# A change to a kernel

A Trainium2 kernel in raw Bass. Each change is traced through the code before it is run; then its result is given, and at the end why.

## The inputs

From the reference program:

~~~python
D_MODEL = 2048
BATCH = 1
SEQ = 512
DEPTH = 1
DEC_BATCH = 8
DEC_SEQ = 8
PAST_LEN = 512
PAGE_SIZE = 128
H_RET = 8
DK_RET = 128
DV_RET = 256
RET_CHUNK = 128
H_SB = 8
D_SB = 128
SB_BLOCK = 128
SB_BIAS_INIT = -8.0
ROPE_BASE = 10000.0
EPS_RMS = 1e-6
EPS_GN = 1e-5
W_RET_QK = H_RET * DK_RET
W_RET_V = H_RET * DV_RET
W_SB = H_SB * D_SB
SPLITS = (W_RET_QK, W_RET_QK, W_RET_V, W_RET_V, W_SB, W_SB, W_SB, W_SB, D_MODEL, D_MODEL)
IN_COLS = 2 * W_RET_QK + 2 * W_RET_V + 4 * W_SB + 2 * D_MODEL
kernel_name = 'retention_stickbreaking_gated_hybrid_step'
_drawn_inputs = setup_inputs
def setup_inputs(seed: int = 0) -> dict:
    key = jax.random.key(seed)
    ks = jax.random.split(key, 14)
    n_pages = PAST_LEN // PAGE_SIZE
    n_used = DEC_BATCH * n_pages
    n_pool = n_used + n_used // 4
    f32 = jnp.float32
    x_prompt = jax.random.normal(ks[0], (BATCH, SEQ, D_MODEL), f32)
    x_sample = jax.random.normal(ks[1], (DEC_BATCH, DEC_SEQ, D_MODEL), f32)
    state_ret = 0.5 * jax.random.normal(ks[2], (DEPTH, DEC_BATCH, H_RET, DK_RET, DV_RET), f32)
    cache_sb_k = jax.random.normal(ks[3], (DEPTH, n_pool, PAGE_SIZE, H_SB, D_SB), f32)
    cache_sb_v = jax.random.normal(ks[4], (DEPTH, n_pool, PAGE_SIZE, H_SB, D_SB), f32)
    page_table = jax.random.permutation(ks[5], n_pool)[:n_used].reshape(DEC_BATCH, n_pages).astype(jnp.int32)
    norm_gain = 1.0 + 0.01 * jax.random.normal(ks[6], (DEPTH, D_MODEL), f32)
    w_in = jax.random.normal(ks[7], (DEPTH, D_MODEL, IN_COLS), f32) * D_MODEL ** -0.5
    sb_bias = SB_BIAS_INIT + 0.1 * jax.random.normal(ks[13], (DEPTH, H_SB), f32)
    ret_gn_gain = 1.0 + 0.01 * jax.random.normal(ks[8], (DEPTH, W_RET_V), f32)
    w_ret_proj = jax.random.normal(ks[9], (DEPTH, W_RET_V, D_MODEL), f32) * W_RET_V ** -0.5
    w_sb_proj = jax.random.normal(ks[10], (DEPTH, W_SB, D_MODEL), f32) * W_SB ** -0.5
    w_out = jax.random.normal(ks[11], (DEPTH, D_MODEL, D_MODEL), f32) * D_MODEL ** -0.5
    final_norm_gain = 1.0 + 0.01 * jax.random.normal(ks[12], (D_MODEL,), f32)
    return {'x_prompt': x_prompt, 'x_sample': x_sample, 'state_ret': state_ret,
            'cache_sb_k': cache_sb_k, 'cache_sb_v': cache_sb_v, 'page_table': page_table,
            'norm_gain': norm_gain, 'w_in': w_in, 'sb_bias': sb_bias, 'ret_gn_gain': ret_gn_gain,
            'w_ret_proj': w_ret_proj, 'w_sb_proj': w_sb_proj, 'w_out': w_out,
            'final_norm_gain': final_norm_gain}
def setup_inputs(seed=0):
    import zlib
    import numpy as np
    out = dict(_drawn_inputs(seed))
    spreads = {}
    factors = {'cache_sb_k': 8.0,
     'cache_sb_v': 8.0,
     'norm_gain': 3.785,
     'sb_bias': 8.0,
     'ret_gn_gain': 8.0,
     'w_sb_proj': 8.0,
     'final_norm_gain': 5.807}
    for name, (base, spread) in spreads.items():
        noise = np.random.default_rng([zlib.crc32(name.encode()), seed]).standard_normal(out[name].shape)
        drawn = base * np.exp(spread * noise) if base else spread * noise
        out[name] = __import__('jax').numpy.asarray(drawn.astype(out[name].dtype))
    for name, factor in factors.items():
        out[name] = (out[name] * factor).astype(out[name].dtype)
    return out
~~~

## The kernel

This version passes the check below. Parts that the changes do not touch are left out, as marked.

~~~python
from contextlib import ExitStack
import numpy as np
import concourse.bass as bass
from concourse import mybir
F32 = mybir.dt.float32
F32R = mybir.dt.float32r
I32 = mybir.dt.int32
ALU = mybir.AluOpType
ACT = mybir.ActivationFunctionType
P = 128
D_MODEL = 2048
SEQ = 512
NB, TS = 8, 8
NS = NB * TS
T = SEQ + NS
# ... lines 16 to 25 left out
EPS_RMS, EPS_GN = 1e-6, 1e-5
# ... lines 27 to 35 left out
_PAIR = dict(a11_in=16, a21_in=16, a22_in=16, a12_in=16, sum_made=4, hi_made=7, lo_made=7, prod=7, comb=7, p1_copied=1)
# ... lines 37 to 40 left out
PER_SB = {k: 2 * v for k, v in _PAIR.items()} | dict(
    z_act0=6, z_act1=1, z_act2=1, z_act3=5, z_dve1=5, z_dve2=5, z_dve3=4, z_read0=6, z_read1=6, z_read2=6, z_read3=9,
    qs=1, zq_ready=2, o_ev=1, lh_done=4, ll_done=3, w_ln=4, l_raw=3, l_ready=3, x_raw=3, x_ready=3, a_ready=4,
    kn=2, vn=2, s_masked=2, ls_low=1, k_out=32, v_out=32, br=1, b_out=16, gate_raw=1, ln_made=1, sig_made=1,
    **{f"k_in{b}": 64 for b in range(8)}, **{f"v_in{b}": 64 for b in range(8)})
PER_PSB = per(4, act0=2, act1=2, m_ready=4, m_out0=32, m_out1=32)
PER_RET = {k: 3 * v for k, v in _PAIR.items()} | dict(
    z_act0=1, z_dve0=5, z_dve1=3, z_act1=2, z_dve2=3, z_act2=1, z_dve3=3, z_read0=6, z_read1=5, z_read2=4, z_read3=3, stat=3,
    on=6, kd=1, qd=1, p_ready=1, km=1, s_ready=1, st_in0=64, st_in1=64, st_new=4, st_out0=64, st_out1=64, r_ready=1, r_out=16,
    rvn=2, rot=1, tab_in=16, tab_used=1, gain_in=16, gain_used=1, s_out=16, gate_raw=1, ln_made=1, sig_made=1, ks_made=1, swapped=2)
# ... lines 51 to 70 left out
    def past(self, name, k):
        v = self.value(name) + k
        if not (isinstance(v, int) and v <= 0):
            self.eng.wait_ge(self.sems[name], v)
# ... lines 75 to 81 left out
        _, _, each, before = self.loop
# ... lines 83 to 87 left out
def build(nc, x_prompt, x_sample, state_ret, cache_k, cache_v, page_table, norm_gain, w_in, sb_bias, gn_gain,
# ... lines 89 to 91 left out
    with ctx:
# ... lines 93 to 96 left out
        S = {n: ctx.enter_context(nc.semaphore(n)) for n in names}
# ... lines 98 to 105 left out
        XH, _ = sb("XH", [P, KT, T], F32R)
        XL, _ = sb("XL", [P, KT, T], F32R)
        t_at = top[0]
        TH, tl_at = sb("TH", [P, 3, 8, HALF], F32R)
        TL, _ = sb("TL", [P, 3, 8, HALF], F32R)
        raw_at = top[0]
        RAW, _ = sb("RAW", [P, 5, 8, P])
        HI, _ = sb("HI", [P, 3, 8, P], F32R)
        LO, _ = sb("LO", [P, 3, 8, P], F32R)
        IDENT, _ = sb("IDENT", [P, P])
        SBB, _ = sb("SBB", [P, H])
        BIAS, _ = sb("BIAS", [P, 1])
        PT, _ = sb("PT", [1, NB * PAGES], I32)
        SSQ, _ = sb("SSQ", [P, 8])
        RSTD, _ = sb("RSTD", [P, 8])
        ws = top[0]
        XN, _ = sb("XN", [P, 5, D_MODEL], at=t_at)
        JUNK, _ = sb("JUNK", [P, D_MODEL], at=raw_at + 2 * 4096)
        QK_, at = sb("QK_", [P, 2, T], at=ws)
        VG, at = sb("VG", [P, 2, T], at=at)
        KN, _ = sb("KN", [P, 5, P], at=at)
        GS_T, _ = sb("GS_T", [P, 2, T], at=at)
        LH, at = sb("LH", [P, ZS0], F32R, at=at)
        NGB, _ = sb("NGB", [P, D_MODEL], at=at)
        RLR, _ = sb("RLR", [P, 8, T], at=at)
        RLB, _ = sb("RLB", [P, 8, T], F32R, at=at)
        KV, at = sb("KV", [P, NB, 4 * P], at=at)
        UO, _ = sb("UO", [P, 2, P], at=at)
        OV, _ = sb("OV", [P, 2, P], at=at)
        ZQ, at = sb("ZQ", [P, 4 * P], at=at)
        RHB, _ = sb("RHB", [P, 8, T], F32R, at=at)
        T1R, _ = sb("T1R", [P, 8, HALF], at=at)
        NGR, _ = sb("NGR", [1, D_MODEL], at=at)
        ZZ, at = sb("ZZ", [P, ZW + 24], at=at)
        LO_, _ = sb("LO_", [P, ZS0], F32R, at=at)
# ... lines 141 to 149 left out
        TLR, _ = sb("TLR", [P, 3, 8, HALF], at=tl_at)
# ... lines 151 to 155 left out
        RTT, _ = sb("RTT", [P, 2, T], at=at)
# ... lines 157 to 162 left out
        RVT, _ = sb("RVT", [P, 2, T], at=at)
# ... lines 164 to 168 left out
        KD, _ = sb("KD", [P, 4, P], at=at)
        VREP, _ = sb("VREP", [P, 2, 2, 4, 4, TS], at=at)
        VHI, _ = sb("VHI", [P, 2, DV], F32R, at=at + 2048)
        VALL, _ = sb("VALL", [P, 2, DV], at=at + 4096)
# ... lines 173 to 175 left out
        KREP, _ = sb("KREP", [P, 2, 4, 4, TS], at=at)
# ... lines 177 to 202 left out
        GT, _ = sb("GT", [P, 2, T], at=t_at + 50688)
# ... lines 204 to 227 left out
        def _(sp):
# ... lines 229 to 344 left out
            gates_out(d_gs, 0, QK_, 0)
# ... lines 346 to 360 left out
            for k in range(2, 4):
                weights(w_sb[0], k * P, 0)
                if k == 3:
                    gates_out(d_gs, 4, QK_, 0)
# ... lines 365 to 550 left out
        def _(pe):
# ... lines 552 to 623 left out
            def product(n, oper=OPER, hook=None):
                xh, xl = oper[n]
                to, w = BANK[INTO[n]], SLOT[n]
                if n == 0:
                    t.past("comb", -2)
                if n == 2:
                    t.past("comb", -1)
                if n == 3:
                    t.past("comb", 0)
                if n == 4:
                    t.past("p1_copied", 1)
                if n == 5:
                    t.past("comb", 2)
                if n == 6:
                    t.past("comb", 4)
# ... lines 639 to 651 left out
            def pair(after, oper=OPER, hook=None):
# ... lines 653 to 657 left out
                t.skip("comb", 7)
# ... lines 659 to 690 left out
            def sb_attention(q):
                if q == 0:
                    pe.wait_ge(S["h0_ev"], 2)
                    for g, blocks in enumerate(((0,), (1,), (2, 3))):
                        t.room(f"z_read{g}")
                        for j in blocks:
                            o, n = BLK[j]
                            c = o - SEG[g][0]
                            mm = pe.matmul(Z[g][:, c:c + n], QK_[:, 1, j * P:(j + 1) * P], QK_[:, 0, j * P:SEQ],
# ... lines 700 to 702 left out
                    pe.matmul(Z[3][0:NS, 0:NS], QK_[:, 1, SEQ:T], QK_[:, 0, SEQ:T], start=True, stop=True)\
# ... lines 704 to 708 left out
                if q == 1:
                    pe.wait_ge(S["h0_ev"], 4)
                    t.past("comb", 0)
# ... lines 712 to 739 left out
                if q == 9:
                    t.take("a_ready", 3)
                    t.take("vn", 2)
                    t.room("z_read2")
                    for j, (o, n) in enumerate(BLK):
                        mm = pe.matmul(Z[2][:, SEQ - n:SEQ], VN[:, j, :], ZZ[:, o:o + n], start=j == 0, stop=j == 3)
                    mm.then_inc(S["z_dve2"], 1)
                if q == 9:
                    t.take("ls_low")
                    t.skip("lh_done")
                    t.room("z_read3")
                    for m, part in ((0, 0), (1, 0), (1, 512), (0, 512)):
                        mm = pe.matmul(Z[3][:, 64 * m:320], MATSR[:, m, :], LO_[:, part + 192 * (1 - m):part + 512 - 256 * m],
                                       start=m == 0 and part == 0, stop=m == 0 and part == 512)
                    mm.then_inc(S["z_dve3"], 1)
                if q == 11:
                    t.take("a_ready")
                    t.room("z_read3")
                    for g in range(2):
                        for c in range(PAGES + 1):
                            for j in range(4):
                                b = 4 * g + j
                                if c == 0:
                                    t.take(f"v_in{b}", 64)
                                a0 = (ZS0 + c * NS if c < PAGES else ZN0) + b * TS
                                mm = pe.matmul(Z[3][32 * j:32 * j + 32, g * P:(g + 1) * P], ZZ[:, a0:a0 + 32],
                                               KV[:, b, c * P:(c + 1) * P] if c < PAGES else VN[:, 4, :],
                                               start=c == 0, stop=c == PAGES)
                    mm.then_inc(S["z_dve3"], 1)
                if q == 12:
                    t.take("o_ev")
                    t.room("z_read3")
                    for g in range(2):
                        mm = transpose(Z[3][:, g * P:(g + 1) * P], OV[:, g, :])
                    mm.then_inc(S["z_dve3"], 1)
            def new_keys():
                t.room("z_read0")
                for j in range(4):
                    mm = transpose(Z[0][:, j * P:(j + 1) * P], QK_[:, 1, j * P:(j + 1) * P])
                mm.then_inc(S["z_act0"], 1)
                t.room("z_read1")
                t.settle()
                transpose(Z[1][0:NS, 0:P], QK_[:, 1, SEQ:T]).then_inc(S["z_dve1"], 1)
            def sb_head(first, new):
                for u in range(2):
                    def after(n):
                        if first and u == 0 and n in (0, 2):
# ... lines 787 to 796 stand in the diff
            first_tile()
            for q in range(4, 16):
                quarter(XH, XL, q % 4 * 4, q % 4 == 0, q % 4 == 3, "act")
                if q == 9:
                    pe.wait_ge(S["h0_ev"], 2)
                    new_keys()
            t.reach("acc_read0")
            sb_head(True, True)
            with pe.Fori(2, H) as i:
                t.enter(i, 2, PER_SB)
                sb_head(False, True)
                t.leave(H - 2)
            sb_head(False, False)
            pair(nothing)
            t.past("comb", -2)
            slot[0] += 2
            for q in range(2):
                pe.wait_ge(S["lows_made"], 6 + 2 * q)
                quarter(RHB, RLB, 4 * q, q == 0, q == 1, "act")
            t.past("comb", 0)
            for p in range(3):
                unit(RHB, RLB, 0, "act", units=1)
            with pe.Fori(1, 4) as i:
                t.enter(i, 1, PER_PSB)
                for p in range(4):
                    unit(RHB, RLB, 0, "act", units=1)
                t.leave(3)
            def chunk_outputs(g):
                if g == 0:
                    t.take("p_ready")
                    t.take("qd")
                    t.take("s_ready")
                t.room(f"z_read{g}")
                for c in (2 * g, 2 * g + 1):
                    o = Z[g][:, (c % 2) * DV:(c % 2 + 1) * DV]
                    mm = pe.matmul(o, PR[:, c, :], RVN[:, c, :], start=True, stop=c == 0)
                    if c:
                        mm = pe.matmul(o, QD[:, c - 1, :], SP_[:, c - 1, :], start=False, stop=True)
                mm.then_inc(S[f"z_dve{g}"], 1)
            def sample_rows(g):
                t.take("st_in0", 32)
                t.take("st_in1", 32)
                if g == 0:
                    t.take("km")
                    t.room("z_read3")
                out = Z[3][:, g * DV:(g + 1) * DV]
                for m in range(2):
                    pe.matmul(out, POP[:, m, g, :, :].rearrange("p b n -> p (b n)"), VOP[:, m, :], start=m == 0, stop=False)
                for j in range(4):
                    b = 4 * g + j
                    mm = pe.matmul(out[32 * j:32 * j + 32, :], QM[:, b * TS:b * TS + 32], ST[:, j // 2, j % 2, :],
                                   start=False, stop=True)
                if g == 1:
                    mm.then_inc(S["z_dve3"], 1)
            def sample_states(g):
                t.room("z_read2")
                t.room("z_read0")
                for k in range(2):
                    for j, z in ((2 * g, 2), (2 * g + 1, 0)):
                        mm = pe.matmul(Z[z][:, k * DV:(k + 1) * DV], KOP[32 * j:32 * j + 32, k, :],
                                       VOP[32 * j:32 * j + 32, k, :], start=True, stop=True)
                        if k == 1:
                            mm.then_inc(S[f"z_dve{z}"], 1)
            def normed_back(g):
                if g == 0:
                    t.take("on", 4)
                t.room(f"z_read{g}")
                for c in range(4):
# ... lines 865 to 878 stand in the diff
                    t.settle()
                    for q in range(4):
                        mm = transpose(Z[3][:, q * P:(q + 1) * P], ON[:, 4 + q // 2, q % 2 * P:(q % 2 + 1) * P])
                    mm.then_inc(S["z_dve3"], 1)
            def values_by_token():
                t.past("comb", 0)
                for g, z in ((0, 2), (1, 1)):
                    t.room(f"z_read{z}")
                    for c in range(4):
                        mm = transpose(Z[z][:, c * P:(c + 1) * P], RVT[:, g, c * P:(c + 1) * P])
                    mm.then_inc(S[f"z_act{z}"], 1)
            def sample_values():
                t.skip("swapped")
                t.take("swapped")
                t.room("z_read0")
                for q in range(4):
                    mm = transpose(Z[0][:, q * P:(q + 1) * P],
                                   VREP[:, q % 2, q // 2, :, :, :].rearrange("p b c n -> p (b c n)"))
                mm.then_inc(S["z_act0"], 1)
            def query_key():
                t.take("rot")
                t.room("z_read0")
                for c in range(4):
                    mm = pe.matmul(Z[0][:, c * P:(c + 1) * P], RQK[:, 1, c * P:(c + 1) * P],
                                   RQK[:, 0, c * P:(c + 1) * P], start=True, stop=True)
                mm.then_inc(S["z_dve0"], 1)
                t.room("z_read1")
                for c in range(4):
                    mm = transpose(Z[1][:, c * P:(c + 1) * P], RQK[:, 1, c * P:(c + 1) * P])
                mm.then_inc(S["z_act1"], 1)
                t.room("z_read3")
                t.settle()
                keys = [KREP[:, g, :, :, :].rearrange("p b c n -> p (b c n)") for g in range(2)]
                queries = RQK[:, 0, SEQ:T].rearrange("p (b m n) -> p m b n", b=4, m=2)
                for g in range(2):
                    pe.matmul(Z[3][:, g * 32:(g + 1) * 32].rearrange("p (b n) -> p b n", b=4), keys[g],
                              queries[:, g, :, :], start=True, stop=True)
                for g in range(2):
                    mm = transpose(Z[3][:, (1 + g) * P:(2 + g) * P], keys[g])
                mm.then_inc(S["z_dve3"], 1)
            def chunk_states():
                t.take("kd")
                t.take("rvn", 2)
                for z, cc in ((1, (0, 1)), (2, (2, 3))):
                    t.room(f"z_read{z}")
                    for c in cc:
                        mm = pe.matmul(Z[z][:, (c % 2) * DV:(c % 2 + 1) * DV], KD[:, c, :], RVN[:, c, :],
# ... lines 926 to 956 left out
            t.past("comb", -2)
# ... lines 958 to 960 left out
            t.past("comb", 0)
# ... lines 962 to 970 left out
            def back(k, src):
                t.past("comb", 0)
# ... lines 973 to 1009 left out
            for pos, n in enumerate(LAST):
                xh, xl = OPER_M[n]
                to, w = BANK[0 if pos == 6 else INTO[n]], SLOT[pos]
                if pos == 0:
                    t.past("comb", -2)
                if pos == 2:
                    t.past("comb", -1)
                if pos == 3:
                    t.past("p1_copied", 1)
                if pos == 4:
                    t.past("comb", 2)
                if pos == 6:
                    t.past("comb", 3)
# ... lines 1023 to 1026 left out
                if pos == 5:
                    t.past("comb", 4)
# ... lines 1029 to 1035 left out
            t.past("comb", 7)
            rows_back(1)
        @block.scalar
        def _(act):
# ... lines 1040 to 1051 left out
            for n in range(6):
                if n < 5:
# ... lines 1054 to 1057 left out
                    act.activation(RSTD[0:rows, n:n + 1], SSQ[0:rows, n:n + 1], ACT.Ln, scale=1.0 / D_MODEL,
                                   bias=EPS_RMS)
                    act.drain()
                    act.activation(RSTD[0:rows, n:n + 1], RSTD[0:rows, n:n + 1], ACT.Exp, scale=-0.5)\
# ... lines 1062 to 1094 left out
            def pair(dst, ready, after, first=False, made=0):
# ... lines 1096 to 1105 left out
                t.skip("comb", 7)
            def log_one_plus(temp, x):
                t.past("comb", 0)
                act.activation(temp[:, :, :], x[:, :, :], ACT.Abs)
                act.drain()
                act.activation(temp[:, :, :], temp[:, :, :], ACT.Exp, scale=-1.0)
                act.drain()
                act.activation(temp[:, :, :], temp[:, :, :], ACT.Ln, bias=1.0).then_inc(S["ln_made"], 1)
            def sigmoid(buf):
                t.take("gate_raw")
                act.activation(buf[:, :, :], buf[:, :, :], ACT.Exp).then_inc(S["sig_made"], 1)
            def gate_parts(n, prev, temp, to):
                if n == 2:
                    log_one_plus(temp, prev)
                if n == 5:
                    sigmoid(to)
# ... lines 1122 to 1125 left out
            def softplus(lo, hi_, parts):
                act.activation(LL[:, lo:hi_], ZZ[:, lo:hi_], ACT.Abs)
                act.drain()
                act.activation(LL[:, lo:hi_], LL[:, lo:hi_], ACT.Exp, scale=-1.0)
                act.drain()
                act.activation(LL[:, lo:hi_], LL[:, lo:hi_], ACT.Ln, bias=1.0).then_inc(S["w_ln"], parts)
# ... lines 1132 to 1138 left out
            def logits_back(g):
                t.take("z_act3")
                act.activation(ZZ[:, ZS0:ZN0].rearrange("p (c b t) -> p c b t", c=PAGES, b=NB)
                               [:, :, 4 * g:4 * g + 4, :],
                               Z[3][:, :].rearrange("p (c b s) -> p c b s", c=PAGES, b=4)[:, :, :, 0:TS],
                               ACT.Identity, scale=SCALE, bias=BIAS[:, 0:1])
                act.drain().then_inc(S["z_read3"], 1)
            def weights_of(j):
                o, n = SEG[j]
                t.take("x_ready")
                act.activation(ZZ[:, o:o + n], ZZ[:, o:o + n], ACT.Exp).then_inc(S["a_ready"], 1)
            def sb_attention(n, a):
                if n == 2:
                    act.activation(BIAS[:, 0:1], SBB[:, bass.ds(a, 1)], ACT.Copy)
                    act.drain()
                    for g, (o, m) in enumerate(SEG):
                        t.take(f"z_act{g}")
                        act.activation(ZZ[:, o:o + m], Z[g][:, 0:m], ACT.Identity, scale=SCALE, bias=BIAS[:, 0:1])
                        act.drain().then_inc(S[f"z_read{g}"], 1)
                    t.take("z_act3")
                    act.activation(ZZ[0:NS, ZN0:ZW], Z[3][0:NS, 0:NS], ACT.Identity, scale=SCALE,
                                   bias=BIAS[0:NS, 0:1])
                    act.activation(QS[:, 0:NS], QK_[:, 0, SEQ:T], ACT.Copy).then_inc(S["qs"], 1)
# ... lines 1162 to 1170 left out
                        act.activation(LH[:, o:o + m], LL[:, o:o + m], ACT.Copy).then_inc(S["lh_done"], 1)
                if n == 5:
                    query_logits(0)
                    t.past("comb", 0)
                    t.room("b_out", 16)
                    act.activation(GG[:, :], VG[:, 1, :], ACT.Abs)
                    act.drain()
                    act.activation(GG[:, :], GG[:, :], ACT.Exp, scale=-1.0)
                    act.drain()
                    act.activation(GG[:, :], GG[:, :], ACT.Ln, bias=1.0).then_inc(S["ln_made"], 1)
                if n == 6:
                    even_keys(4)
                    logits_back(0)
                if n == 7:
                    even_keys(6)
                    weights_of(0)
                if n == 8:
                    query_logits(1)
                    weights_of(1)
                    t.take("gate_raw")
                    act.activation(GG[:, :], GG[:, :], ACT.Exp).then_inc(S["sig_made"], 1)
                if n == 9:
                    logits_back(1)
                    act.drain()
                    softplus(ZS0, ZW, 1)
                    weights_of(2)
                    t.take("s_masked")
                    act.activation(LO_[:, 512:1024], LL[:, 0:512], ACT.Copy).then_inc(S["lh_done"], 1)
                if n == 11:
                    t.take("s_masked")
                    act.activation(ZZ[:, ZS0:ZN0], ZZ[:, ZS0:ZN0], ACT.Exp)
                    act.activation(ZZ[0:NS, ZN0:ZW], ZZ[0:NS, ZN0:ZW], ACT.Exp).then_inc(S["a_ready"], 1)
            def new_keys():
                t.take("z_act0")
                act.activation(KN[:, 0:4, :], Z[0][:, :].rearrange("p (n d) -> p n d", n=4), ACT.Copy)\
                    .then_inc(S["kn"], 1)
                act.drain().then_inc(S["z_read0"], 1)
            def x_high(to, raw, k):
                act.wait_ge(S["t_raw"], k)
                act.activation(to, raw, ACT.Copy).then_inc(S["rh_done"], 1)
            def nothing():
                pass
            def sb_head(a, new, first=False):
                for u, dst in enumerate((QK_, VG)):
                    def after(n):
                        if first and 7 * u + n == 2:
                            act.wait_ge(S["zz_set"], 1)
# ... lines 1218 to 1225 stand in the diff
                    evacuate(0, QK_[:, 0, :])
                if q == 7:
                    x_high(TH[:, 1], TLR[:, 1], 2)
                    evacuate(1, QK_[:, 1, :])
                if q == 8:
                    x_high(TH[:, 0], TLR[:, 0], 3)
                if q == 10:
                    x_high(TH[:, 2], TLR[:, 2], 4)
                    new_keys()
                if q == 11:
                    evacuate(0, VG[:, 0, :])
                if q < 12:
                    split()
                if q == 12:
                    hi(0, True)
                if q == 14:
                    act.wait_ge(S["w_free1"], 4)
                    x_high(x_part(0, 1), T1R[:, :, :], 4)
                if q == 15:
                    evacuate(1, VG[:, 1, :])
            t.skip("h0_ev", 4)
            sb_head(0, True, True)
            with act.Fori(2, H) as i:
                t.enter(i, 2, PER_SB)
                sb_head(i - 1, True)
                t.leave(H - 2)
            sb_head(H - 1, False)
            def first_out():
                t.take("g_out0", 16)
            def branch_high(k):
                act.activation(RHB[:, k:k + 2, :], RLR[:, k:k + 2, :], ACT.Copy).then_inc(S["rh_done"], 1)
            def beside_third(n):
                gate_parts(n, VG, GS_T, VG)
                if n == 5:
                    act.wait_ge(S["rl_in"], 64)
                    act.wait_ge(S["v_out"], 32 * H)
                    branch_high(0)
                    branch_high(2)
            pair(QK_, first_out, beside_third)
            splits[0] += 2
            t.past("prod", -1)
            split()
            split()
            branch_high(4)
            branch_high(6)
            t.past("prod", 0)
            split()
            t.take("g_out1", 16)
            for k in range(16):
# ... lines 1275 to 1277 left out
                if k == 0:
                    log_one_plus(GS_T, QK_)
                if k == 1:
                    sigmoid(QK_)
# ... lines 1282 to 1288 left out
            def rstd(lo, hi_):
                t.take("stat")
                act.activation(RS5[:, lo:hi_], MV[:, lo:hi_, 1], ACT.Ln, bias=EPS_GN)
                act.drain()
                act.activation(RS5[:, lo:hi_], RS5[:, lo:hi_], ACT.Exp, scale=-0.5)
                act.activation(NM5[:, lo:hi_], MV[:, lo:hi_, 0], ACT.Copy, scale=-1.0)
                act.drain()
                for c in range(lo, hi_):
                    act.activation(NM5[:, c:c + 1], NM5[:, c:c + 1], ACT.Copy, scale=RS5[:, c:c + 1])
                act.drain()
            def apply_norm(lo, hi_, g):
                rstd(lo, hi_)
                for c in range(lo, hi_):
                    act.activation(ON[:, c, :], Z[g][:, (c - lo) * DV:(c - lo + 1) * DV], ACT.Identity,
                                   scale=RS5[:, c:c + 1], bias=NM5[:, c:c + 1]).then_inc(S["on"], 1)
# ... lines 1304 to 1313 left out
            def ret_new(n):
                if n == 9:
                    t.past("comb", 0)
# ... lines 1317 to 1320 left out
                if n == 16:
                    t.past("comb", 0)
# ... lines 1323 to 1331 left out
                if n == 17:
# ... lines 1333 to 1341 left out
                    act.activation(VALL[:, :, :], rows, ACT.Copy, scale=TAB[:, T_MV:T_MV + 1]).then_inc(S["ks_made"], 1)
                    act.drain().then_inc(S["z_read0"], 1)
                if n == 19:
                    t.take("z_act1")
                    act.activation(KD[:, :, :], Z[1][:, :].rearrange("p (n d) -> p n d", n=4), ACT.Copy,
                                   scale=TAB[:, T_KP:T_KP + 1]).then_inc(S["kd"], 1)
                    act.drain().then_inc(S["z_read1"], 1)
            def head(a):
                for u, dst in enumerate((RQK, RVT, RG)):
# ... lines 1351 to 1359 left out
                    def after(n):
                        if u == 0:
                            if a is None:
                                gate_parts(n, RG, RTT, RG)
                            else:
                                gate_parts(n, RG, RT, RT)
# ... lines 1366 to 1370 left out
            for k in range(3, 8):
# ... lines 1372 to 1378 left out
                def after(n):
                    if k > 3:
                        gate_parts(n, (RG, RQK)[k % 2], RTT, (RG, RQK)[k % 2])
# ... lines 1382 to 1387 left out
            for u in range(8):
# ... lines 1389 to 1397 left out
                def after(n):
                    if u == 0:
                        gate_parts(n, RG, RT, RT)
                    else:
                        gate_parts(n, GR_TO[u - 1], RTT if u < 3 else RT, GR_TO[u - 1])
# ... lines 1403 to 1420 left out
            def merge_body(c0, first, last):
                for p in range(4):
# ... lines 1423 to 1429 left out
                    if first and p == 1:
                        sigmoid(RG)
# ... lines 1432 to 1469 left out
            def scales(lo_, hi_):
                t.take("sq_sum")
                act.activation(RSTD[:, lo_:hi_], SSQ[:, lo_:hi_], ACT.Ln, scale=1.0 / D_MODEL, bias=EPS_RMS)
                act.drain()
                act.activation(RSTD[:, lo_:hi_], RSTD[:, lo_:hi_], ACT.Exp, scale=-0.5)
                act.drain().then_inc(S["rs_f"], 1)
            def scaled(n):
                act.activation(HH[:, n, :], HH[:, n, :], ACT.Copy, scale=RSTD[:, n:n + 1]).then_inc(S["y_act"], 1)
# ... lines 1478 to 1505 left out
        def _(dve):
# ... lines 1507 to 1556 left out
            def finish(dst):
                t.past("prod", -1)
                dve.tensor_tensor(dst[:, 1, 0:HALF], dst[:, 1, 0:HALF], BANK[2], ALU.add).then_inc(S["comb"], 1)
                t.past("prod", 0)
                dve.tensor_tensor(dst[:, 0, HALF:T], dst[:, 0, HALF:T], BANK[3], ALU.add).then_inc(S["comb"], 1)
# ... lines 1562 to 1575 left out
            def pair(dst, last, after, made=0):
# ... lines 1577 to 1594 left out
                dve.tensor_tensor(dst[:, 0, HALF:T], dst[:, 0, 0:HALF], BANK[1], ALU.add).then_inc(S["comb"], 1)
# ... lines 1596 to 1599 left out
                dve.tensor_tensor(dst[:, 1, 0:HALF], dst[:, 0, HALF:T], BANK[2], ALU.add).then_inc(S["comb"], 1)
# ... lines 1601 to 1604 left out
                dve.tensor_tensor(dst[:, 1, HALF:T], dst[:, 1, 0:HALF], BANK[3], ALU.add).then_inc(S["comb"], 1)
                dve.tensor_tensor(dst[:, 0, HALF:T], dst[:, 0, HALF:T], BANK[3], ALU.add).then_inc(S["comb"], 1)
# ... lines 1607 to 1609 left out
                dve.tensor_tensor(dst[:, 0, 0:HALF], dst[:, 0, 0:HALF], BANK[0], ALU.add).then_inc(S["comb"], 1)
# ... lines 1611 to 1613 left out
            def argument(to, temp, x):
                t.take("ln_made")
                dve.scalar_tensor_tensor(to[:, :, :], x[:, :, :], 0.0, temp[:, :, :], ALU.min, ALU.subtract)\
                    .then_inc(S["gate_raw"], 1)
            def gate_parts(n, prev, temp):
                if n == 4:
                    argument(prev, temp, prev)
                    t.skip("sig_made")
# ... lines 1622 to 1657 left out
            def sb_attention(n):
# ... lines 1659 to 1670 left out
                if n == 7:
                    t.take("ln_made")
                    dve.scalar_tensor_tensor(GG[:, :], VG[:, 1, :], 0.0, GG[:, :], ALU.min, ALU.subtract)\
                        .then_inc(S["gate_raw"], 1)
                if n == 8:
                    less_later(2)
                if n == 9:
                    t.take("w_ln")
                    dve.scalar_tensor_tensor(LL[:, 256:512], ZZ[:, ZS0:ZN0], 0.0, LL[:, ZS0:ZN0], ALU.max, ALU.add)
                    dve.scalar_tensor_tensor(LL[:, 192:256], ZZ[:, ZN0:ZW], 0.0, LL[:, ZN0:ZW], ALU.max, ALU.add)
                    dve.drain()
                    dve.tensor_tensor(LL[:, 192:256], LL[:, 192:256], KEEP[:, 0, :], ALU.mult)
                    for c in (2, 1, 0):
                        dve.drain()
                        ins = dve.tensor_tensor(LL[:, c * NS:(c + 1) * NS], LL[:, 320 + c * NS:320 + (c + 1) * NS],
                                                LL[:, (c + 1) * NS:(c + 2) * NS], ALU.add)
                    ins.then_inc(S["s_masked"], 1)
                    t.take("sig_made")
                    dve.tensor_tensor(GG[:, :], GG[:, :], VG[:, 1, :], ALU.mult)
                    dve.drain()
                    t.skip("lh_done", 3)
                    t.take("lh_done")
                    dve.tensor_tensor(LO_[:, 0:512], LL[:, 0:512], LO_[:, 512:1024].bitcast(F32), ALU.subtract)\
                        .then_inc(S["ls_low"], 1)
                if n == 10:
                    t.take("z_dve3")
                    dve.tensor_tensor(ZZ[:, ZS0:ZN0], ZZ[:, ZS0:ZN0], Z[3][:, 64:320], ALU.subtract)
                    dve.tensor_tensor(ZZ[0:NS, ZN0:ZW], ZZ[0:NS, ZN0:ZW], Z[3][0:NS, 0:NS], ALU.subtract)
                    dve.drain().then_inc(S["z_read3"], 1)
                    dve.tensor_tensor(ZZ[0:NS, ZN0:ZW], ZZ[0:NS, ZN0:ZW], KEEP[0:NS, 1, :], ALU.min)\
                        .then_inc(S["s_masked"], 1)
                    t.take("z_dve2")
                    dve.tensor_tensor(GG[:, 0:SEQ], Z[2][:, :], GG[:, 0:SEQ], ALU.mult)
                    dve.drain().then_inc(S["z_read2"], 1)
                if n == 12:
                    t.take("z_dve3")
                    dve.tensor_copy(OV[:, :, :], Z[3][:, 0:256].rearrange("p (g d) -> p g d", g=2))\
                        .then_inc(S["o_ev"], 1)
                    dve.drain().then_inc(S["z_read3"], 1)
                if n == 13:
                    t.take("z_dve3")
                    by_sample = "p (b t) -> p b t"
                    dve.tensor_tensor(GG[:, SEQ:T].rearrange(by_sample, b=NB),
                                      Z[3][:, 0:256].rearrange("p (b s) -> p b s", b=NB)[:, :, 0:TS],
                                      GG[:, SEQ:T].rearrange(by_sample, b=NB), ALU.mult).then_inc(S["br"], 1)
                    dve.drain().then_inc(S["z_read3"], 1)
            def sb_head(new, first=False):
                for u, dst in enumerate((QK_, VG)):
                    def after(n):
                        sb_attention(7 * u + n)
# ... lines 1721 to 1727 stand in the diff
                    split()
                if q == 1:
                    dve.drain()
                    rebuild(T1R[:, :, :], 0, 0)
                if q == 2:
                    rebuild(TLR[:, 1], 0, 1)
                if q == 3:
                    rebuild(TLR[:, 0], 1, 1)
                if q == 4:
                    x_difference(T1R[:, :, :], TLR[:, 1], T1R[:, :, :])
                if q == 5:
                    x_difference(TLR[:, 1], TLR[:, 0], TLR[:, 1])
                if q == 6:
                    x_difference(TLR[:, 0], TLR[:, 0], T1R[:, :, :])
                if q == 7:
                    rebuild(TLR[:, 2], 1, 0)
                if q == 8:
                    x_difference(TLR[:, 2], TLR[:, 2], TLR[:, 0])
                if q in (9, 10, 11):
                    k = (1, 0, 2)[q - 9]
                    x_low(TL[:, k], TLR[:, k], TH[:, k])
                if q == 12:
                    new_keys()
            dve.wait_ge(S["vecs"], 48)
            dve.memset(QS[:, NS:NS + 24], 0.0)
            dve.memset(VN[:, 4, :], 0.0)
            lo(0)
            sums()
            x_low(x_part(0, 1, True), T1R[:, :, :], x_part(0, 1))
            dve.drain()
            dve.memset(ZZ[:, ZN0:ZW + 24], 0.0).then_inc(S["zz_set"], 1)
            dve.drain()
            sb_head(True, True)
            with dve.Fori(2, H) as i:
                t.enter(i, 2, PER_SB)
                sb_head(True)
                t.leave(H - 2)
            sb_head(False)
            def branch_low(k):
                t.take("rh_done")
                dve.tensor_tensor(RLB[:, k:k + 2, :], RLR[:, k:k + 2, :], RHB[:, k:k + 2, :].bitcast(F32), ALU.subtract)\
                    .then_inc(S["lows_made"], 1)
            def beside_third(n):
                gate_parts(n, VG, GS_T)
                if n == 5:
                    branch_low(0)
                    branch_low(2)
            pair(QK_, VG, beside_third)
# ... lines 1776 to 1780 left out
            finish(QK_)
            split()
            for k in range(16):
# ... lines 1784 to 1786 left out
                if k == 1:
                    argument(QK_, GS_T, QK_)
# ... lines 1789 to 1811 left out
                dve.drain().then_inc(S["z_read2"], 1)
            def normalise(lo_, hi_, zb):
                for c in range(lo_, hi_):
                    dve.bn_stats(STAT[:, c, :], zb[:, (c - lo_) * DV:(c - lo_ + 1) * DV])
                dve.drain()
                for c in range(lo_, hi_):
                    ins = dve.bn_aggr(MV[:, c, :], STAT[:, c, :])
                ins.then_inc(S["stat"], 1)
            def sample_state(j):
                s = j % 2
                z = 2 - 2 * s
                t.take(f"z_dve{z}")
                dve.scalar_tensor_tensor(ST[:, s, :, :], ST[:, s, :, :], TAB[:, T_G8:T_G8 + 1],
                                         Z[z][:, :].rearrange("p (k e) -> p k e", k=2), ALU.mult, ALU.add)\
                    .then_inc(S["st_new"], 1)
                dve.drain().then_inc(S[f"z_read{z}"], 1)
                if j == 3:
                    dve.drain().then_inc(S["tab_used"], 1)
            def gated(g):
                t.take(f"z_dve{g}")
                dve.tensor_tensor(RT[:, g, 0:SEQ], Z[g][:, :], RG[:, g, 0:SEQ], ALU.mult)
                dve.drain().then_inc(S[f"z_read{g}"], 1)
            def gated_samples():
                t.take("z_dve3")
                for g in range(2):
                    by_token = Z[3][:, g * P:(g + 1) * P]
                    by_token = bass.AP(by_token.tensor, by_token.offset,
                                       [list(by_token.ap[0]), [2 * P, 2], [32, 4], [1, TS]])
                    groups = "p (m k t) -> p m k t"
                    ins = dve.tensor_tensor(RT[:, g, SEQ:T].rearrange(groups, k=4, t=TS), by_token,
                                            RG[:, g, SEQ:T].rearrange(groups, k=4, t=TS), ALU.mult)
                ins.then_inc(S["r_ready"], 1)
                dve.drain().then_inc(S["z_read3"], 1)
            def ret_attention(n):
                if n == 0:
                    prompt_states()
                if n == 3:
                    t.take("z_dve0")
                    normalise(0, 2, Z[0])
                if n == 4:
                    t.take("z_dve1")
                    normalise(2, 4, Z[1])
                if n == 5:
                    sample_state(0)
                    sample_state(1)
                if n in (8, 9):
                    gated(n - 8)
# ... lines 1859 to 1864 stand in the diff
                    gated_samples()
                if n == 20:
                    t.take("r_out", 16)
            def rotary(part):
                if part == 0:
                    t.take("swapped")
                    t.skip("swapped")
                    dve.tensor_tensor(RTT[:, :, :], RTT[:, :, :], one(RCS[:, 1, :]).broadcast_to([P, 2, T]), ALU.mult)
                if part == 1:
                    dve.tensor_tensor(RQK[:, :, :], RQK[:, :, :], one(RCS[:, 0, :]).broadcast_to([P, 2, T]), ALU.mult)
                    dve.drain()
                if part == 2:
                    dve.tensor_tensor(RQK[:, :, :], RQK[:, :, :], RTT[:, :, :], ALU.add).then_inc(S["rot"], 1)
            def ret_new(n):
                if n in (10, 11, 12):
                    rotary(n - 10)
                if n == 19:
                    t.take("tab_in", 16)
                    t.take("z_dve0")
                    dve.tensor_tensor(PR[:, :, :], Z[0][:, :].rearrange("p (c n) -> p c n", c=4),
                                      one(TAB[:, T_DP:T_DP + P]).broadcast_to([P, 4, P]), ALU.mult)\
                        .then_inc(S["p_ready"], 1)
                    dve.drain().then_inc(S["z_read0"], 1)
                    t.take("z_dve3")
                    dve.tensor_tensor(PSF[:, :, :], Z[3][:, 0:64].rearrange("p (g n) -> p g n", g=2),
                                      one(TAB[:, T_DS:T_DS + 32]).broadcast_to([P, 2, 32]), ALU.mult)
                    rows = Z[3][:, P:3 * P].rearrange("p (g d) -> p g d", g=2)
                    dve.tensor_scalar(KHI[:, :, :], rows, TAB[:, T_KC:T_KC + 1], None, ALU.mult)
                    dve.tensor_scalar(KALL[:, :, :], rows, TAB[:, T_KR:T_KR + 1], None, ALU.mult)
                    dve.drain().then_inc(S["z_read3"], 1)
                    dve.tensor_copy(PSH[:, :, :], PSF[:, :, :])
                    dve.tensor_scalar(PSA[:, :, :], PSF[:, :, :], TAB[:, T_KM:T_KM + 1], None, ALU.mult)
                    dve.drain()
                    for g in range(2):
                        own = "p (a b n) -> p a b n"
                        dve.scalar_tensor_tensor(POP[:, g, :, g:g + 3:2, 0:TS],
                                                 PSH[:, g, :].rearrange(own, a=2, b=2).bitcast(F32), TAB[:, T_SK:T_SK + 1],
                                                 PSA[:, g, :].rearrange(own, a=2, b=2), ALU.mult, ALU.add)
                    dve.scalar_tensor_tensor(KOP[:, :, :], KHI[:, :, :].bitcast(F32), TAB[:, T_SK:T_SK + 1], KALL[:, :, :],
                                             ALU.mult, ALU.add)
                    t.take("ks_made")
                    dve.scalar_tensor_tensor(VOP[:, :, :], VHI[:, :, :].bitcast(F32), TAB[:, T_SV:T_SV + 1], VALL[:, :, :],
                                             ALU.mult, ALU.add)
                    dve.drain().then_inc(S["km"], 1)
            def head(a):
                for u, dst in enumerate((RQK, RVT, RG)):
                    def after(n):
                        if a is None and u == 0:
                            gate_parts(n, RG, RTT)
# ... lines 1914 to 1919 left out
            for k in range(3, 8):
                def after(n):
                    if k > 3:
                        gate_parts(n, (RG, RQK)[k % 2], RTT)
# ... lines 1924 to 1933 left out
            for u in range(8):
                def after(n):
                    if u:
                        gate_parts(n, GR_TO[u - 1], RTT if u < 3 else RT)
# ... lines 1938 to 2085 left out
            def last_sum(to, a, b, done):
                t.past("prod", done)
                dve.tensor_tensor(to, a, b, ALU.add).then_inc(S["comb"], 1)
# ... lines 2089 to 2135 left out
        def _(pool):
# ... lines 2137 to 2147 left out
            def sb_attention():
                for g in range(3):
                    mask(LL, 0.0, "l_raw", "l_ready", g)
                for o, n in SEG:
                    t.take("lh_done")
                    pool.tensor_tensor(LO_[:, o:o + n], LL[:, o:o + n], LH[:, o:o + n].bitcast(F32), ALU.subtract)\
                        .then_inc(S["ll_done"], 1)
                t.skip("lh_done")
                for g in range(3):
                    mask(ZZ, NO, "x_raw", "x_ready", g)
            with pool.Fori(0, H) as i:
                t.enter(i, 0, PER_SB)
                sb_attention()
# ... lines 2161 to 2240 left out
~~~

## The check

Each version is built for the chip and then run in the instruction-level simulator with its race detector on. The run must end, and the outputs must be finite and agree with the reference within bounds. A version can fail by a data race, a semaphore race, a deadlock, NaN or inf, wrong values, a read of memory that it has not written, or a refusal by the build. The simulator fills memory that was never written with NaN and refuses most reads of bytes that still belong to an earlier tile.

## Change 1, to the kernel above

~~~diff
--- before.py
+++ after.py
@@ -787,10 +787,10 @@
                             pe.wait_ge(S["lows_made"], 3 + n // 2)
                         if first and u == 0 and n == 1:
                             t.reach("acc_read1")
-                        sb_attention(7 * u + n)
-                        if new and 7 * u + n == 8:
+                        if new and 7 * u + n == 9:
                             t.past("comb", 0)
                             new_keys()
+                        sb_attention(7 * u + n)
                     pair(after)
             def nothing(n):
                 pass
@@ -865,14 +865,16 @@
                     mm = transpose(Z[g][:, c * P:(c + 1) * P], ON[:, c, g * P:(g + 1) * P])
                 mm.then_inc(S[f"z_dve{g}"], 1)
             def ret_attention(n):
-                if n in (1, 2):
-                    chunk_outputs(n - 1)
+                if n == 2:
+                    chunk_outputs(0)
+                    chunk_outputs(1)
                 if n in (2, 10):
                     sample_rows(n // 10)
                 if n in (4, 10):
                     sample_states(n // 10)
-                if n in (6, 7):
-                    normed_back(n - 6)
+                if n == 7:
+                    normed_back(0)
+                    normed_back(1)
                 if n == 15:
                     t.take("on", 2)
                     t.room("z_read3")
@@ -1218,8 +1220,15 @@
                         sb_attention(7 * u + n, a)
                         if new and 7 * u + n == 10:
                             new_keys()
-                        if not new and u == 1:
-                            gate_parts(n, QK_, GS_T, QK_)
+                        if not new and u == 1 and n == 2:
+                            t.past("comb", 0)
+                            act.activation(GS_T[:, :, :], QK_[:, :, :], ACT.Abs)
+                        if not new and u == 1 and n == 3:
+                            act.activation(GS_T[:, :, :], GS_T[:, :, :], ACT.Exp, scale=-1.0)
+                        if not new and u == 1 and n == 4:
+                            act.activation(GS_T[:, :, :], GS_T[:, :, :], ACT.Ln, bias=1.0).then_inc(S["ln_made"], 1)
+                        if not new and u == 1 and n == 6:
+                            sigmoid(QK_)
                     pair(dst, nothing, after, first and u == 0, 1 if first and u == 0 else 0)
             for q in range(16):
                 if q == 3:
@@ -1721,7 +1730,7 @@
                         if new and 7 * u + n == 10:
                             new_keys()
                         if not new and u == 1:
-                            gate_parts(n, QK_, GS_T)
+                            gate_parts(n - 1, QK_, GS_T)
                     pair(dst, None if first and u == 0 else (VG, QK_)[u], after, 1 if first and u == 0 else 0)
             for q in range(16):
                 if q < 12:
@@ -1859,6 +1868,7 @@
                 if n == 12:
                     t.take("z_dve3")
                     normalise(4, 6, Z[3])
+                if n == 15:
                     sample_state(2)
                     sample_state(3)
                 if n == 16:
~~~

### Trace

1. The diff, in order.
 - PE `sb_head`: `new_keys()` (reads QK_, writes Z[0] and Z[1]; `z_act0`, `z_dve1`) moves from after step 8 to before `sb_attention(9)`.
 - PE `ret_attention`: `chunk_outputs(0)` goes from step 1 to 2 (Z[0], `z_dve0`), and `normed_back(0)` from 6 to 7 (Z[0], `z_dve0`).
 - ACT `sb_head(..., False)`, u == 1: `gate_parts` becomes Abs at n 2, Exp at 3, Ln at 4 and `sigmoid(QK_)` at 6 (GS_T, QK_, `ln_made`, `sig_made`).
 - DVE: the argument of the same gate is taken with `n - 1`, so at n 5 (`ln_made`, `gate_raw`).
 - DVE `ret_attention`: `sample_state(2)` and `(3)` go from step 12 to 15 (Z[2], Z[0], ST, `st_new`, `tab_used`).

2. PE `new_keys`: can the move change which increment a reader meets? Bank 0 signals `z_act0` and bank 1 signals `z_dve1`. The step 9 code touches Z[2] with `z_dve2` and Z[3] with `z_dve3`. Nothing in it uses Z[0] or Z[1], so the order of increments on `z_act0` and `z_dve1` is the same. ACT and DVE still take them at step 10.

3. Are the keys finished? Step 9 is u = 1, n = 2; `t.skip("comb", 7)` ran at the end of pair u = 0, so `t.past("comb", 0)` still means all seven sums of that pair. The base is the same at n 1 and n 2. Could PE now block? `z_read0` and `z_read1` answer banks filled earlier, and `new_keys` needs nothing from `a_ready` or `ls_low`, which come after it. The keys are read before the next pair rewrites QK_: ACT's `t.take("z_act0")` at step 10 orders that. No fault arises here.

4. `chunk_outputs(0)` at step 2. DVE takes `z_dve0` at step 3 and `z_dve1` at step 4. PE signals both at step 2, in the order 0, 1. The takes `p_ready`, `qd`, `s_ready` stand inside g == 0, still first. `sample_rows(0)` follows with bank 3. `sample_states(0)` at step 4 waits for `z_read0`, which follows statistics made from step 3 on; PE reaches step 4 two steps after feeding bank 0. No circular wait is in the printed lines.

5. `normed_back(0)` at step 7. DVE takes `z_dve0` for `sample_state(1)` at step 5 (j = 1, s = 1, z = 0), then for `gated(0)` at step 8. PE signals at 4 and at 7. The count order is chunk output, state, normed, as before, and `t.take("on", 4)` still precedes both groups.

6. DVE `sample_state(2)` and `(3)` at step 15. PE fills Z[2] and Z[0] at step 10 and signals `z_dve2` and `z_dve0`. The next DVE take of `z_dve0` is `ret_new(19)`, so the order holds. Does ST change under a PE read? `sample_rows(1)` precedes `sample_states(1)` on PE, and the skill's TensorE page has matmuls complete in program order, so the state's `z_dve` signal covers those reads.

7. Who reuses Z[2] and Z[0] after step 10? `values_by_token` (Z[2]) and `sample_values` (Z[0]) ask for room. Counting `z_read0`: chunk output, state, normed, state, sample values, query-key make 6, agreeing with `z_read0=6`; `z_read2` makes 4. The waits therefore protect the banks. A cycle would need PE to ask for room before the products that DVE needs to reach step 15; the call steps of those two functions are left out. ACT handles Z[0] for values at 17, and `gated_samples` sits at 16, which leaves space after 15. `tab_used` is delayed likewise; SP's waits on it and on `st_new` are left out. This remains a possible hang, without a printed line for it.

8. Gate cross-engine order. Ln at ACT n 4 signals `ln_made`; DVE takes it at n 5 and writes QK_, signalling `gate_raw`; ACT's sigmoid takes `gate_raw` at n 6. Does shifting drop a DVE part? The printed DVE `gate_parts` acts only at n == 4, reached at n = 5, with `t.skip("sig_made")`. One `ln_made`, one `gate_raw` and one `sig_made` remain. SP's wait for the finished gate is left out. `t.past("comb", 0)` still stands before the first QK_ read.

9. Gate order inside ACT. The old path was
 `act.activation(temp, x, ACT.Abs)`, `act.drain()`, Exp, `act.drain()`, Ln. The new one has
 `act.activation(GS_T[:, :, :], QK_[:, :, :], ACT.Abs)` at n 2,
 `act.activation(GS_T[:, :, :], GS_T[:, :, :], ACT.Exp, scale=-1.0)` at n 3, and Ln on GS_T at n 4. Both drains went with the block, and none of the three is preceded by a wait on its predecessor: Abs and Exp carry no increment at all.

10. Does something between them close it? At step 9, `logits_back(1)`, softplus and their drains run in `sb_attention(9, a)`, before Abs, so they do not cover it. At step 10 the printed ACT attention has no branch, and `new_keys()` with its drain is skipped because `new` is False. At step 11 (n 4) `t.take("s_masked")` waits on DVE work that was fed by earlier ACT results, not by the Exp on GS_T. What remains is the pair's own split and bank copy, in left-out lines.

11. Is program order on one engine enough? The skill's Vector page measures a same-engine read-after-write as stale without a semaphore or something between, including a ScalarE accumulator output used by the next op; one intervening DVE op removed it there, which is a timing observation for that engine. For ScalarE the Trainium skill states strict FIFO, not completion before the next start. The kernel drains such chains elsewhere even when other work stands between: `rotary` multiplies RTT at step 10 and drains at 11 before the sum at 12.

12. Could the pair's waits order it by a round trip? HI has three slots, so a split at n 3 waits for a product some splits back; that product need not follow a split issued after the Abs. The printed lines show no such edge.

13. Weighing. Steps 2 to 6 close. Step 7 leaves a hang only if unseen calls sit early. The undrained Abs, Exp, Ln chain on GS_T is a read-after-write without a printed ordering, met on the last `sb_head`. A left-out drain in the ACT pair would close it. The forecast is a data race on GS_T, with sizeable room for a pass.

Verdict before the run: it fails with a data race (chance of passing: 42 in 100).

### Result

The version failed with a data race.

~~~text
RaceCondition: Single-core race (core 0)
READ(GS_T_67) without proper synchronization with prior op WRITE(GS_T_67) which is Activation instruction #454, but this READ is only synchronized with Activation instructions through #451.
Prior Instruction I-11871 : ACT Activation wait:S[comb]>=105 out=[dt.float32@GS_T_67_set:[[1152, 128], [1, 1152]]] in=[dt.float32@QK__64_set:[[1152, 128], [1, 1152]], 0, 1, 0] func=ActivationFunctionType.Abs 
Current Instruction I-11877 : ACT Activation out=[dt.float32@GS_T_67_set:[[1152, 128], [1, 1152]]] in=[dt.float32@GS_T_67_set:[[1152, 128], [1, 1152]], 0, -1, 0] func=ActivationFunctionType.Exp 
~~~

## Trying a fix

Step 9 found this fault: prior I-11871, Activation #454, is its Abs writing `GS_T`; current I-11877 is its Exp, ordered only through #451. The same slip lies between Exp and Ln. Each lost `act.drain()` must return, directly before its reader.

~~~diff
--- before.py
+++ after.py
@@ -1225,6 +1225,8 @@
                             act.activation(GS_T[:, :, :], QK_[:, :, :], ACT.Abs)
                         if not new and u == 1 and n == 3:
+                            act.drain()
                             act.activation(GS_T[:, :, :], GS_T[:, :, :], ACT.Exp, scale=-1.0)
                         if not new and u == 1 and n == 4:
+                            act.drain()
                             act.activation(GS_T[:, :, :], GS_T[:, :, :], ACT.Ln, bias=1.0).then_inc(S["ln_made"], 1)
                         if not new and u == 1 and n == 6:
~~~

The drains complete Abs before Exp and Exp before Ln, as in `log_one_plus`, while the three stay at n 2, 3 and 4. They carry no increment, so no count or space total moves, and they wait only for ACT's own work. The main risk is a second fault hidden by the first: the states moved to step 15 could meet an earlier wait on `z_read2` or `z_read0` in left-out calls. A pass is more likely. Chance of passing: 77 in 100.

The patched version passed the check.

The run confirms that the two drains clear the race and that no second fault that the check sees hid behind it; neither drain was tested alone, and the patched version was not run on a chip. It cures the fault and keeps every moved line. At n 3 and n 4 ACT now waits for all its earlier work. "directly before its reader" is too strict: a drain anywhere between writer and reader serves.

## Why change 1 failed

Issue order on ACT does not order a read after a write for the race detector; a drain between them, or a wait on an increment ordered after the write, must. The message reports that this order is missing, and by the PSUM page a drain waits until the engine is idle. Before the change, the two `act.drain()` lines of `log_one_plus` protected this chain.

A chip result is unclear. The Vector page measures stale same-engine reads between consecutive instructions, a ScalarE accumulator output among them, but says one intervening DVE op removes them; here other ACT work likely stands between, in left-out lines.

The trace in hindsight. Steps 9 and 10 decide the case, and they hold. Step 12 rested on the left-out split lines; the message settles its doubt, since the synchronization it reports at Exp ends before Abs. That also settles step 10's remaining doubt about the pair's own split and bank copy for Abs to Exp; Exp to Ln without a drain was not run alone. Step 7's possible hang, which rested on left-out call steps and SP waits, does not occur in the simulator: the patched version keeps the moved `sample_state(2)` and `sample_state(3)` and passes. Step 3's moved `new_keys()` is likewise kept there, but that step names too little: `z_act0` is signalled before the transpose into bank 1, which also reads `QK_`, so ACT's `t.take("z_act0")` does not cover that read; it is signalled by `z_dve1`.

To carry over. When a drained chain of ScalarE activations is split over several steps of a software pipeline, check that a drain, or a wait on an increment ordered after the write, still stands between each write and its read; other work placed between the pieces on the same engine does not by itself order them for the race detector.
